# A change to a kernel

A Trainium2 kernel in Tile. Each change is traced through the code before it is run; then its result is given, and at the end why.

## The reference

~~~python
import jax, jax.numpy as jnp
from jax import lax
import numpy as np
D_MODEL = 2048
BATCH = 1
SEQ = 512
DEPTH = 2
DEC_BATCH = 8
DEC_SEQ = 1
PAST_LEN = 4096
PAGE_SIZE = 128
D_MIX = D_MODEL
CONV_WIDTH = D_MIX // 2
RET_WIDTH = D_MIX - CONV_WIDTH
CONV_K = 3
RET_HEADS = 4
RET_HEAD_DIM = RET_WIDTH // RET_HEADS
RET_CHUNK = 128
ROPE_BASE = 10000.0
PLE_DIM = 256
NORM_EPS = 1e-6
GN_EPS = 1e-6
IN_COLS = 4 * CONV_WIDTH + 4 * RET_WIDTH
kernel_name = "hybrid_conv_retention_decoder_step"
def rmsnorm(x, g):
    xf = x.astype(jnp.float32)
    y = xf * lax.rsqrt(jnp.mean(xf * xf, axis=-1, keepdims=True) + NORM_EPS)
    return (y * g.astype(jnp.float32)).astype(x.dtype)
def rope(x, pos):
    half = x.shape[-1] // 2
    inv = jnp.power(ROPE_BASE, -jnp.arange(half, dtype=jnp.float32) / half)
    ang = pos.astype(jnp.float32)[:, None] * inv[None, :]
    cos = jnp.cos(ang)[None, :, None, :]
    sin = jnp.sin(ang)[None, :, None, :]
    xf = x.astype(jnp.float32)
    x1, x2 = xf[..., :half], xf[..., half:]
    return jnp.concatenate([x1 * cos - x2 * sin, x1 * sin + x2 * cos], axis=-1)
def retention_log_gamma():
    return jnp.log1p(-jnp.exp2(-5.0 - jnp.arange(RET_HEADS, dtype=jnp.float32)))
def retention_chunk(S, q, k, v, log_gamma):
    L = q.shape[1]
    idx = jnp.arange(L, dtype=jnp.float32)
    diff = idx[:, None] - idx[None, :]
    decay = jnp.where(diff >= 0.0,
                      jnp.exp(log_gamma[:, None, None] * jnp.maximum(diff, 0.0)[None]),
                      0.0)
    scores = jnp.einsum('blhd,bmhd->bhlm', q, k) * decay[None]
    intra = jnp.einsum('bhlm,bmhe->blhe', scores, v)
    q_dec = jnp.exp(log_gamma[None, :] * (idx[:, None] + 1.0))
    inter = jnp.einsum('blhd,bhde->blhe', q, S) * q_dec[None, :, :, None]
    k_dec = jnp.exp(log_gamma[None, :] * (L - 1.0 - idx[:, None]))
    S_new = (jnp.exp(log_gamma * L)[None, :, None, None] * S
             + jnp.einsum('blhd,blhe->bhde', k * k_dec[None, :, :, None], v))
    return S_new, intra + inter
def retention(q, k, v, S0, log_gamma):
    B, L, H, Dk = q.shape
    C = RET_CHUNK if L % RET_CHUNK == 0 else L
    n = L // C
    def to_chunks(t):
        return t.reshape(B, n, C, H, t.shape[-1]).transpose(1, 0, 2, 3, 4)
    def step(S, qkv):
        qc, kc, vc = qkv
        return retention_chunk(S, qc, kc, vc, log_gamma)
    S_final, o = lax.scan(step, S0, (to_chunks(q), to_chunks(k), to_chunks(v)))
    o = o.transpose(1, 0, 2, 3, 4).reshape(B, L, H, v.shape[-1])
    return o, S_final
def short_conv(u, buf, w):
    L = u.shape[1]
    ext = jnp.concatenate([buf.astype(u.dtype), u], axis=1)
    y = w[0] * ext[:, 0:L]
    for j in range(1, CONV_K):
        y = y + w[j] * ext[:, j:j + L]
    return y, ext[:, -(CONV_K - 1):]
def split_projection(z):
    widths = [CONV_WIDTH] * 4 + [RET_WIDTH] * 4
    points = [int(s) for s in np.cumsum(widths)[:-1]]
    return jnp.split(z, points, axis=-1)
def trunk_layer(x, p_i, pos, conv_buf, ret_S, norm_g, w_in, conv_w, gn_g, w_out, w_pg, w_ple):
    Bsz, L, _ = x.shape
    h = rmsnorm(x, norm_g)
    z = h @ w_in
    b_c, c_c, x_c, g_c, q, k, v, g_r = split_projection(z)
    conv_y, new_buf = short_conv(c_c * x_c, conv_buf, conv_w)
    y_conv = b_c * conv_y * jax.nn.silu(g_c)
    q = rope(q.reshape(Bsz, L, RET_HEADS, RET_HEAD_DIM), pos)
    k = rope(k.reshape(Bsz, L, RET_HEADS, RET_HEAD_DIM), pos) * (RET_HEAD_DIM ** -0.5)
    v = v.reshape(Bsz, L, RET_HEADS, RET_HEAD_DIM).astype(jnp.float32)
    o, new_S = retention(q, k, v, ret_S.astype(jnp.float32), retention_log_gamma())
    mu = jnp.mean(o, axis=-1, keepdims=True)
    var = jnp.mean(jnp.square(o - mu), axis=-1, keepdims=True)
    o = ((o - mu) * lax.rsqrt(var + GN_EPS)).reshape(Bsz, L, RET_WIDTH)
    y_ret = (o * gn_g.astype(jnp.float32)).astype(x.dtype) * jax.nn.silu(g_r)
    x = x + jnp.concatenate([y_conv, y_ret], axis=-1) @ w_out
    x = x + jax.nn.sigmoid(x @ w_pg) * (p_i @ w_ple)
    return x, new_buf, new_S.astype(x.dtype)
def setup_inputs(seed: int = 0) -> dict:
    key = jax.random.key(seed)
    ks = jax.random.split(key, 16)
    f32 = jnp.float32
    return {
        "x_prompt": jax.random.normal(ks[0], (BATCH, SEQ, D_MODEL), f32),
        "x_sample": jax.random.normal(ks[1], (DEC_BATCH, DEC_SEQ, D_MODEL), f32),
        "state_conv": jax.random.normal(ks[2], (DEPTH, DEC_BATCH, CONV_K - 1, CONV_WIDTH), f32),
        "state_ret": 0.5 * jax.random.normal(ks[3], (DEPTH, DEC_BATCH, RET_HEADS, RET_HEAD_DIM, RET_HEAD_DIM), f32),
        "p_prompt": jax.random.normal(ks[4], (DEPTH, BATCH, SEQ, PLE_DIM), f32),
        "p_sample": jax.random.normal(ks[5], (DEPTH, DEC_BATCH, DEC_SEQ, PLE_DIM), f32),
        "norm_g": 1.0 + 0.02 * jax.random.normal(ks[6], (DEPTH, D_MODEL), f32),
        "w_in": jax.random.normal(ks[7], (DEPTH, D_MODEL, IN_COLS), f32) * D_MODEL ** -0.5,
        "conv_w": jax.random.normal(ks[8], (DEPTH, CONV_K, CONV_WIDTH), f32) * CONV_K ** -0.5,
        "gn_g": 1.0 + 0.02 * jax.random.normal(ks[9], (DEPTH, RET_WIDTH), f32),
        "w_out": jax.random.normal(ks[10], (DEPTH, D_MIX, D_MODEL), f32) * D_MIX ** -0.5,
        "w_pg": jax.random.normal(ks[11], (DEPTH, D_MODEL, D_MODEL), f32) * D_MODEL ** -0.5,
        "w_ple": jax.random.normal(ks[12], (DEPTH, PLE_DIM, D_MODEL), f32) * PLE_DIM ** -0.5,
        "final_g": 1.0 + 0.02 * jax.random.normal(ks[13], (D_MODEL,), f32),
    }
def reference(x_prompt, x_sample, state_conv, state_ret, p_prompt, p_sample,
              norm_g, w_in, conv_w, gn_g, w_out, w_pg, w_ple, final_g):
    pos_prompt = jnp.arange(SEQ, dtype=jnp.int32)
    pos_sample = PAST_LEN + jnp.arange(DEC_SEQ, dtype=jnp.int32)
    hp, hs = x_prompt, x_sample
    conv_p, ret_p, conv_s, ret_s = [], [], [], []
    for i in range(DEPTH):
        buf0 = jnp.zeros((BATCH, CONV_K - 1, CONV_WIDTH), x_prompt.dtype)
        S0 = jnp.zeros((BATCH, RET_HEADS, RET_HEAD_DIM, RET_HEAD_DIM), jnp.float32)
        hp, nb, nS = trunk_layer(hp, p_prompt[i], pos_prompt, buf0, S0,
                                 norm_g[i], w_in[i], conv_w[i], gn_g[i], w_out[i], w_pg[i], w_ple[i])
        conv_p.append(nb)
        ret_p.append(nS)
        hs, nb, nS = trunk_layer(hs, p_sample[i], pos_sample, state_conv[i], state_ret[i],
                                 norm_g[i], w_in[i], conv_w[i], gn_g[i], w_out[i], w_pg[i], w_ple[i])
        conv_s.append(nb)
        ret_s.append(nS)
    y_prompt = rmsnorm(hp, final_g)
    y_sample = rmsnorm(hs, final_g)
    return (y_prompt, y_sample, jnp.stack(conv_p), jnp.stack(ret_p), jnp.stack(conv_s), jnp.stack(ret_s))
_drawn_inputs = setup_inputs
def setup_inputs(seed=0):
    import zlib
    import numpy as np
    out = dict(_drawn_inputs(seed))
    spreads = {}
    factors = {'gn_g': 5.722, 'final_g': 2.753}
    for name, (base, spread) in spreads.items():
        noise = np.random.default_rng([zlib.crc32(name.encode()), seed]).standard_normal(out[name].shape)
        drawn = base * np.exp(spread * noise) if base else spread * noise
        out[name] = __import__('jax').numpy.asarray(drawn.astype(out[name].dtype))
    for name, factor in factors.items():
        out[name] = (out[name] * factor).astype(out[name].dtype)
    return out
~~~

## The kernel

This version passes the check below. Parts that the changes do not touch are left out, as marked.

~~~python
from contextlib import ExitStack
import concourse.bass as bass
import concourse.tile as tile
from concourse import mybir
from concourse._compat import with_exitstack
F32 = mybir.dt.float32
F32R = mybir.dt.float32r
AF = mybir.ActivationFunctionType
ALU = mybir.AluOpType
MUL, ADD, SUB = ALU.mult, ALU.add, ALU.subtract
P = 128
D = 2048
KT = D // P
DEPTH = 2
SEQ = 512
NS = 8
T = SEQ + NS
TH = T // 2
TF = 264
CW = 1024
CJ = CW // P
H = 4
HD = 256
# ... lines 24 to 30 stand in the diff
CHL = 3
# ... lines 32 to 50 stand in the diff
    return list(range(0, s, 2)) + list(range(1, s, 2)) + list(range(s, KT))
class Slots:
    def __init__(self, pool, n):
        self.pool = pool
        self.free = list(range(n))
        self.used = {}
        self.count = 0
    def get(self, dtype=F32):
        i = self.free.pop(0)
        self.count += 1
        t = self.pool.tile([P, T], dtype, tag=f"s{i}", name=f"slot{i}_{self.count}")
        self.used[id(t)] = (t, i)
        return t
    def getr(self):
        return self.get(F32R)
    def put(self, *slots):
# ... lines 67 to 86 stand in the diff
            self.count += 1
            self.freed[i : i + n] = [self.count] * n
class Banks:
    def __init__(self, pool, n):
        self.pool = pool
        self.free = list(range(n))
        self.used = {}
    def get(self, n=TH):
        i = self.free.pop(0)
        t = self.pool.tile([P, 512], F32, tag=f"g{i}", name="ps_g")[:, :n]
        self.used[id(t)] = (t, i)
        return t
    def put(self, *banks):
        for t in banks:
            self.free.append(self.used.pop(id(t))[1])
class Val:
    def __init__(self, done, ps=None, slot=None):
        self.finish, self.ps, self.slot = done, ps, slot
    def __iter__(self):
        if self.ps is None:
            yield slice(0, T), self.slot
        else:
            yield slice(0, TH), self.ps[0]
            yield slice(TH, T), self.ps[1]
    def done(self):
        if self.ps is None:
            self.finish(self.slot)
        else:
            self.finish(*self.ps)
# ... lines 116 to 122 stand in the diff
        t = self.x if n.start == 0 else self.y
        return t[:, :TH], t[:, TH:T]
@with_exitstack
def trunk_kernel(
    ctx: ExitStack,
    tc: tile.TileContext,
    xT, pT, wi, wo, wg, wp, fin, sconv, sret, vecs, cosT, sinT, dmask, ident_d,
    o_y, o_ys, o_yl, o_conv, o_retp, o_rets,
):
    nc = tc.nc
    V, S, G, PE, DMA = nc.vector, nc.scalar, nc.gpsimd, nc.tensor, nc.sync
    const = ctx.enter_context(tc.tile_pool(name="const", bufs=1))
    spool = ctx.enter_context(tc.tile_pool(name="slots", bufs=1))
    small = ctx.enter_context(tc.tile_pool(name="small", bufs=2))
    pg = ctx.enter_context(tc.tile_pool(name="pg", bufs=1, space=bass.MemoryType.PSUM))
    pr = ctx.enter_context(tc.tile_pool(name="pr", bufs=3, space=bass.MemoryType.PSUM))
# ... lines 139 to 145 stand in the diff
    def load(src):
        raw = raw_ring.get(src.shape[1] // P)
        DMA.dma_start(raw, src)
        return raw
    def split_w(raw, slot=False):
        n = raw.shape[1]
        hi, lo = (getr()[:, :n] if slot and not split_ring.fits(n // P) else split_ring.get(n // P) for _ in range(2))
        with tc.high_priority(offset=WPRIO):
            S.activation(hi, raw, AF.Copy)
            V.tensor_tensor(lo, raw, F(hi), SUB)
        return hi, lo
    def chunks(a, b, most=CH):
        n = (b - a + most - 1) // most
        e = [a + (b - a) * i // n for i in range(n + 1)] if n else [a]
        return list(zip(e, e[1:]))
    def parts(src, a, b, slot=False):
        raw = load(src[:, P * a : P * b])
        w = split_w(raw, slot)
        raw_ring.put(raw)
# ... lines 165 to 169 left out
    LEFT, RIGHT = slice(0, TH), slice(TH, T)
    def product(out, w, c, xs, start, stop, more=False):
        for i, (xh, xl) in enumerate(xs):
            m = slice(P * (c + i), P * (c + i) + P)
            mm3(out, w[0][:, m], w[1][:, m], xh, xl, start and i == 0, stop and i == len(xs) - 1, more)
    def at(ops, ks, n):
        return [ops[k].view(n) for k in ks]
    def acc(n):
        return [banks.get() for _ in range(n)]
    def aside():
        if later:
            later.pop(0)()
    def gemm(ops, src, s):
        ps = acc(2)
        ks = k_order(s)
        for a, b in chunks(0, KT):
            w = parts(src, a, b)
            for j in range(a, b):
                for h, n in enumerate((LEFT, RIGHT)):
# ... lines 189 to 199 stand in the diff
        def early(fn, *args):
            with tc.high_priority():
                fn(*args)
        def raws(src, first):
            w = raw_ring.get(q)
            for i, j in chunks(0, q, CHL):
                DMA.dma_start(w[:, P * i : P * j], src[:, P * (first + i) : P * (first + j)])
            return w
        def add(out, x, y, op):
            for i, j in chunks(0, q, CHA):
                n = slice(P * i, P * j)
                with tc.high_priority(offset=WPRIO):
                    V.tensor_tensor(out[:, n], x[:, n], y[:, n], op)
        def times(out, raw, xs, start, more):
            for i, j in chunks(0, q, CHS):
                w = split_w(raw[:, P * i : P * j])
                product(out, w, 0, xs[i:j], start and i == 0, j == q, more)
                split_ring.put(*w)
        def copy(out, ps):
            early(S.activation, out, ps, AF.Copy)
        def plus(out, x, y):
# ... lines 221 to 248 stand in the diff
            product(c, p1, 0, at(ops, range(i, j), RIGHT), first, last)
            product(a, p1, 0, at(ops, range(i, j), LEFT), False, last, True)
            split_ring.put(*p1)
            product(d, p0, 0, at(ops, range(i, j), LEFT), False, last, True)
            product(b, p0, 0, at(ops, range(i, j), RIGHT), False, last, True)
            split_ring.put(*p0)
        if c is not None:
            plus(z1[:, RIGHT], c, z1[:, RIGHT])
            banks.put(c)
        copy(z1[:, LEFT], a)
# ... lines 259 to 282 stand in the diff
        V.tensor_tensor(t12[:, RIGHT], f1[:, RIGHT], t12[:, LEFT], SUB)
        V.tensor_tensor(t34[:, LEFT], f1[:, RIGHT], f0[:, RIGHT], SUB)
# ... lines 285 to 302 stand in the diff
                V.tensor_tensor(lo, src[:, n], F(hi), SUB)
            else:
                S.activation(hi, src[:, n], AF.Identity, scale=g)
                V.scalar_tensor_tensor(lo, src[:, n], g, F(hi), MUL, SUB)
        if free_src:
            put(src)
        return op
    vec = const.tile([P, 160], F32, name="vec")
    def norm_g(l, k):
        return vec[:, 16 * l + k : 16 * l + k + 1]
# ... lines 313 to 324 left out
    ident = const.tile([P, P], F32, name="ident")
# ... lines 326 to 333 left out
    decay = const.tile([P, H, 3], F32, name="decay")
# ... lines 335 to 337 left out
    yc = dram.tile([DEPTH, CJ, P, T], F32, name="yc")
    x1s = dram.tile([DEPTH, KT, P, T], F32, name="x1s")
    x2s = dram.tile([DEPTH, KT, P, T], F32, name="x2s")
# ... lines 341 to 343 left out
    class Rms:
        def __init__(self):
            self.acc = get()
            self.n = 0
# ... lines 348 to 356 left out
        def root(self, n0=0, n1=T, ps=None):
# ... lines 358 to 361 left out
            for i, a in enumerate(starts):
# ... lines 363 to 369 left out
        def diagonal(self, r5p, n0=0, n1=T):
            dg = get()
            for i, a in enumerate(range(n0, n1, P)):
# ... lines 373 to 375 left out
        def spread(self, dg, n0=0, n1=T):
            rb = get()
            for a in range(n0, n1, SEQ):
                w = min(SEQ, n1 - a)
                ps = pr.tile([P, 512], F32, tag="r", name="ps_r2")
                PE.matmul(ps[:, :w], ones, dg[:, a : a + w], start=True, stop=True)
                S.activation(rb[:, a : a + w], ps[:, :w], AF.Copy)
            put(dg)
# ... lines 384 to 390 stand in the diff
        if b == 1:
            raw = raw_ring.get(3)
            DMA.dma_start(raw.rearrange("p (m n) -> p m n", n=P), wi[0, 0:3, :, :P].rearrange("m p n -> p m n"))
            DMA.dma_start(vec, vecs)
            x = get()
            for n in (LEFT, RIGHT):
                DMA.dma_start(x[:, n], xT[0, :, n])
            xs.append(x)
            w = split_w(raw)
            ws = [[t[:, P * m : P * m + P] for t in w] for m in range(3)]
        else:
            for i in range(max(b - a, 3)):
                if i < 3:
                    raws.append(load(wi[0, i, :, P * a : P * b]))
                if i < b - a:
                    x = get()
                    DMA.dma_start(x, xT[a + i])
                    xs.append(x)
# ... lines 409 to 435 stand in the diff
            DMA.dma_start(rc, cosT)
            DMA.dma_start(rs, sinT)
            with tc.high_priority():
# ... lines 439 to 445 left out
        def times(out, z, table):
            for n, v in z:
                V.tensor_tensor(out[:, n], v, table[:, n], MUL)
        def copied(ps):
            t = get()
            for n, v in zip((LEFT, RIGHT), ps):
                S.activation(t[:, n], v, AF.Copy)
            banks.put(*[v for v in ps if v is not over])
            return Val(put, slot=t)
        def rope(z0, z1):
            t1, t2, t3, t4 = get(), get(), get(), get()
            times(t1, z0, rc)
            times(t2, z0, rs)
            times(t3, z1, rs)
            times(t4, z1, rc)
            V.tensor_tensor(t1, t1, t3, SUB)
            V.tensor_tensor(t4, t4, t2, ADD)
            put(t2, t3)
            for z in (z0, z1):
                z.done()
            return [t1, t4]
        def silu(z):
            g = get()
            times(g, z, rb)
            z.done()
            S.activation(g, g, AF.Silu)
# ... lines 472 to 476 left out
        def sample_step(h, b):
            st, kb = get(), get()
            DMA.dma_start(st[:, :512], sret[l, h, b])
            DMA.dma_start(kb[:, :512], kq[l, h, b].rearrange("c d -> (c d)").partition_broadcast(P))
            S.activation(st[:, :512], st[:, :512], AF.Identity, scale=gam(h))
            k = kb[:, 256:512]
            for e in range(2):
                c = slice(256 * e, 256 * e + 256)
                V.scalar_tensor_tensor(st[:, c], k, vs[:, h, e, b : b + 1], st[:, c], MUL, ADD)
            DMA.dma_start(o_rets[l, h, b], st[:, :512])
            for e in range(2):
                c = slice(256 * e, 256 * e + 256)
# ... lines 489 to 513 stand in the diff
            return zs
        def aside_copy(h, i, tiles):
            for d, t in enumerate(tiles):
                DMA.dma_start(hs[l, h, i + d], t[:, :SEQ])
            put(*tiles)
        def retain(h):
            mt = 8 * h
            qks = small.tile([P, 4, 32], F32, tag="qks", name="qks")
            G.memset(qks, 0.0)
            if l == 0 and h == 0:
                q = rope(copied(first[0]), copied(first[1]))
            else:
                q = rope(*head(mt))
            for d in range(2):
# ... lines 528 to 534 stand in the diff
                S.activation(qks[:, 2 + d, :NS], kf[d][:, SEQ:T], AF.Copy)
            aside_copy(h, 2, kf)
            qkt = small.tile([P, 4, 32], F32, tag="qkt", name="qkt")
            V.transpose(qkt.rearrange("p a b -> p (a b)"), qks.rearrange("p a b -> p (a b)"))
            for g in range(4):
                DMA.dma_start(kq[l, h, :, :, 32 * g : 32 * g + 32], qkt[32 * g : 32 * g + NS])
            vf = []
            for e, z in enumerate(head(mt + 4)):
                t = z.slot if z.ps is None else copied(z.ps).slot
                V.scalar_tensor_tensor(vs[:, h, e, :], t[:, SEQ:T], 1.0 / 16, rb[:, SEQ:T], MUL, MUL)
                vf.append(t)
            aside_copy(h, 4, vf)
            todo.extend((h, b) for b in range(NS))
            gts = [silu(z) for z in head(mt + 6)]
            for e, gt in enumerate(gts):
                S.activation(gs[:, 2 * h + e], gt[:, SEQ:T], AF.Copy)
            aside_copy(h, 6, gts)
            later.extend(steps(h))
        def steps(h):
            e = {}
            def fetch(i, c):
                t = get()
                src = hs[l, h, i : i + 2, :, CK * c : CK * c + CK].rearrange("m p n -> p m n")
# ... lines 558 to 693 left out
            def s6():
                state(1)
                within(1)
# ... lines 697 to 703 stand in the diff
        r2 = get()
        V.tensor_tensor(r2, rb, rb, MUL)
        def again(src, k):
            x = get()
            DMA.dma_start(x, src[l, k])
            return x
        def retained(k):
            t = get()
            DMA.dma_start(t[:, :SEQ], ys[l, k])
            S.activation(t[:, SEQ:T], gs[:, k], AF.Copy)
            return t
# ... lines 715 to 730 stand in the diff
            times(u, zx, u)
            zx.done()
            S.activation(ncv[:, j, 0:2], u[:, SEQ - 2 : SEQ], AF.Copy)
            sv = ncv[:, j, 2:18].rearrange("p (b r) -> p b r", r=2)
            S.activation(sv[:, :, 0], scv[:, j, 1, :], AF.Copy)
            S.activation(sv[:, :, 1], u[:, SEQ:T], AF.Copy)
            t = get()
            S.activation(t, u, AF.Identity, scale=conv_w(l, 2, j))
            V.scalar_tensor_tensor(t[:, 1:SEQ], u[:, 0 : SEQ - 1], conv_w(l, 1, j), t[:, 1:SEQ], MUL, ADD)
            V.scalar_tensor_tensor(t[:, 2:SEQ], u[:, 0 : SEQ - 2], conv_w(l, 0, j), t[:, 2:SEQ], MUL, ADD)
            V.scalar_tensor_tensor(t[:, SEQ:T], scv[:, j, 1, :], conv_w(l, 1, j), t[:, SEQ:T], MUL, ADD)
# ... lines 742 to 794 stand in the diff
                z.done()
# ... lines 796 to 810 stand in the diff
            out = []
            for i in range(2):
                pe = get()
                for h, n in enumerate((LEFT, RIGHT)):
                    ps = pr.tile([P, 512], F32, tag="r", name="ps_p")
                    product(ps[:, :TH], w, 2 * i, at(pops, range(2), n), True, True)
                    S.activation(pe[:, n], ps[:, :TH], AF.Copy)
# ... lines 818 to 843 stand in the diff
                    S.activation(sg[:, n], v, AF.Sigmoid)
                z.done()
# ... lines 846 to 848 left out
                if l < DEPTH - 1 or m < SPILL:
                    DMA.dma_start(x2s[l, m + i], x)
# ... lines 851 to 862 stand in the diff
            wpl = parts(wp[l, m0 // 2], 0, 4)
            def wide(ps, n, xs, w, view):
                for i, (xh, xl) in enumerate(xs):
                    mm3(ps, xh[:, n], xl[:, n], view(w[0], i), view(w[1], i), i == 0 and w[2], i == len(xs) - 1 and w[3])
# ... lines 867 to 869 left out
            for i in range(tail):
                ps = pr.tile([P, 512], F32, tag="r", name="ps_p")
                product(ps[:, :TF], wpl, 2 * i, [(p.x[:, n0], p.y[:, n0]) for p in pops], True, True)
                pe = get()
                S.activation(pe[:, n0], ps[:, :TF], AF.Copy)
                pes.append(pe)
# ... lines 876 to 878 left out
            for j, n in enumerate(blocks):
                c = slice(PC * j, PC * j + PC)
                wide(ps_p[:, c], n, [(p.x, p.y) for p in pops], (*wpl, True, True), pe_view)
                for i in range(tail):
                    PE.transpose(ps_x[:, PC * j + P * i : PC * j + P * i + P], x2[m0 + i][:, n], ident)
            S.activation(pts[:, :512], ps_p, AF.Copy)
# ... lines 885 to 887 left out
            ws = [parts(wg[l, m0 + c // 4], c % 4 * 4, c % 4 * 4 + 4, True) for c in range(8)]
# ... lines 889 to 896 left out
            def update(x, pe, ps):
                sg = get()
                t = sg[:, : x.shape[-1]]
                S.activation(t, ps, AF.Sigmoid)
                banks.put(ps)
                V.tensor_tensor(t, t, pe, MUL)
                V.tensor_tensor(x, x, t, ADD)
                return sg, t
# ... lines 905 to 930 left out
            for j, n in enumerate(blocks):
                ps = banks.get(PC)
                for c, w in enumerate(ws):
                    xs = [(ops[2 * c + k].x, ops[2 * c + k].y) for k in range(2)]
# ... lines 935 to 955 left out
                if j == 0:
                    outputs(HEAD_OUTPUTS, KT)
                    V.tensor_tensor(few, few, rb[:, 256:TF].unsqueeze(1).broadcast_to([P, KT, NS]), MUL)
                    DMA.dma_start(o_ys, few)
            for j, n in enumerate(blocks):
                q = slice(j, j + 1)
                for g in range(0, m0, 4):
                    ps = pr.tile([P, 512], F32, tag="r", name="ps_y") if j and g else banks.get(512)
                    w = min(4, m0 - g)
                    for i in range(w):
                        PE.transpose(ps[:, P * i : P * i + P], x2[g + i][:, n], ident)
# ... lines 967 to 969 left out
                    else:
                        S.activation(o[:, : P * w], ps[:, : P * w], AF.Copy, scale=power[:, q])
                    if not (j and g):
                        banks.put(ps)
                    if w < 4:
                        c = slice(P * w, P * w + PC)
                        V.scalar_tensor_tensor(o[:, c], xts[:, PC * j : PC * j + PC], power[:, q], gain[:, :PC], MUL, MUL)
# ... lines 977 to 983 stand in the diff
    flat = osum.rearrange("p e h b -> p e (h b)")
    ps = pr.tile([P, 512], F32, tag="r", name="ps_sm")
# ... lines 986 to 989 left out
    for e in range(2):
        V.tensor_tensor(dl[:, e], flat[:, e], ps[:, :n], SUB)
    V.tensor_tensor(sq, dl, dl, MUL)
    ps = pr.tile([P, 512], F32, tag="r", name="ps_sv")
# ... lines 994 to 1001 left out
    for h in range(H):
# ... lines 1003 to 1005 left out
def kernel(**inputs):
# ... lines 1007 to 1014 left out
    def rows(w):
# ... lines 1016 to 1027 left out
    wi = tiles(a["w_in"])[:, order]
    mix = list(range(8, 16)) + list(range(8))
    wi = packed(wi, [h + c for h, c in zip(HEADS, CONVS)])
    wo = packed(tiles(a["w_out"])[:, :, :, mix], OUTS)
    wg = packed(tiles(a["w_pg"]), GATES)
# ... lines 1033 to 1035 left out
    xT = np.ascontiguousarray(np.concatenate([a["x_prompt"][0], a["x_sample"][:, 0]], 0).T).reshape(KT, P, T)
# ... lines 1037 to 1055 left out
    dmask = np.where(diff >= 0, np.exp(lg[:, None, None] * np.maximum(diff, 0)), 0.0).astype(f32)
# ... lines 1057 to 1062 left out
    args = {n: nc.dram_tensor(n, v.shape, F32, kind="ExternalInput").ap() for n, v in arrays.items()}
    args.update({n: nc.dram_tensor(n, s, F32, kind="ExternalOutput").ap() for n, s in outs.items()})
# ... lines 1065 to 1077 left out
~~~

## The check

Each version is built for the chip and then run in the instruction-level simulator with its race detector on. The run must end, and the outputs must be finite and agree with the reference within bounds. A version can fail by a data race, a semaphore race, a deadlock, NaN or inf, wrong values, a read of memory that it has not written, or a refusal by the build. The simulator fills memory that was never written with NaN and refuses most reads of bytes that still belong to an earlier tile. Tile gives a tile its slot at its first write; tiles of one tag take their slots in the order in which the code first writes them, while other ready work may be reordered; a deadlock over slots is found when the kernel is built.

## Change 1, to the kernel above

~~~diff
--- before.py
+++ after.py
@@ -24,7 +24,7 @@
 PLE = 256
 PAST = 4096
 EPS = 1e-6
-NSLOT = 74
+NSLOT = 75
 CH = 4
 CHS = 3
 CHA = 3
@@ -32,19 +32,23 @@
 CK = 256
 BUSY = 10**9
 HEAD_OUTPUTS = 8
-SPILL = 12
-SPILL_X = 0
-SPILL_Y = 0
-EARLY_OUT, EARLY_GATE, EARLY_NEXT = 7, 8, 10
+SPILL = 14
+SPILL_X = 14
+SPILL_Y = 7
+RESERVE_OUT = 8
+RESERVE_GATE = 8
+RESERVE_NEXT = 10
+MORE_HEAD, MORE_CONV, MORE_OUT, MORE_GATE = 2, 1, 2, 2
 ROOT = (0, 3)
 SPREAD = (0, 6)
-HEADS = [[0, 0, 0, 4, 6, 8, 8, 10, 8, 8, 8, 8, 8, 8, 8, 6], [4, 6, 6, 6, 6, 10, 8, 10, 10, 10, 10, 10, 10, 10, 10, 8]]
-CONVS = [[6, 8, 8, 14, 10, 14, 14, 14, 14, 14, 14, 14, 14, 14, 14, 4], [6, 10, 12, 14, 14, 14, 14, 14, 14, 14, 12, 14, 14, 14, 14, 4]]
-OUTS = [[0, 4, 8, 12, 14, 14, 14, 10], [0, 4, 8, 12, 14, 14, 14, 10]]
-GATES = [[2, 6, 4, 14, 14, 14, 10, 0], [2, 6, 6, 14, 14, 14, 12, 0]]
+HEADS = [[0, 0, 0, 4, 8, 12] + [14] * 10, [4, 8, 12] + [14] * 13]
+CONVS = [[14] * 2 + [16] * 14] * 2
+OUTS = [[4, 8, 12] + [16] * 5] * 2
+GATES = [[4, 8, 12] + [16] * 5, [4, 8, 12] + [14] * 4 + [0]]
 WPRIO = 20
 LATE = 0
-RAW, SPLIT = 36, 60
+RAW = 32
+SPLIT = 60
 def F(ap):
     return ap.bitcast(F32)
 def k_order(s):
@@ -67,20 +71,25 @@
         for t in slots:
             self.free.append(self.used.pop(id(t))[1])
 class Ring:
-    def __init__(self, pool, n, dtype, name):
+    def __init__(self, pool, n, dtype, name, step=1):
+        self.step = step
         self.mem = pool.tile([P, n * P], dtype, name=name)
         self.freed = [0] * n
         self.used = {}
         self.count = 0
+    def starts(self, n):
+        if self.step == 1:
+            return range(len(self.freed) - n + 1)
+        return range(0, len(self.freed) - n + 1, self.step if n > 4 else 4)
     def get(self, n):
-        _, i = min((max(self.freed[i : i + n]), i) for i in range(len(self.freed) - n + 1))
+        _, i = min((max(self.freed[i : i + n]), i) for i in self.starts(n))
         t = self.mem[:, P * i : P * (i + n)]
         assert max(self.freed[i : i + n]) < BUSY
         self.freed[i : i + n] = [BUSY] * n
         self.used[id(t)] = (t, i, n)
         return t
     def fits(self, n):
-        return min(max(self.freed[i : i + n]) for i in range(len(self.freed) - n + 1)) < BUSY
+        return min(max(self.freed[i : i + n]) for i in self.starts(n)) < BUSY
     def put(self, *parts):
         for t in parts:
             _, i, n = self.used.pop(id(t))
@@ -116,7 +125,7 @@
 class Op:
     def __init__(self, x, y, halves):
         self.x, self.y, self.halves = x, y, halves
-        self.slots = [x, y]
+        self.slots = [x] if y is None else [x, y]
     def view(self, n):
         if not self.halves:
             return self.x[:, n], self.y[:, n]
@@ -139,7 +148,7 @@
     dram = ctx.enter_context(tc.tile_pool(name="dram", bufs=1, space=bass.MemoryType.DRAM))
     slots = Slots(spool, NSLOT)
     get, getr, put = slots.get, slots.getr, slots.put
-    raw_ring = Ring(const, RAW, F32, "raw")
+    raw_ring = Ring(const, RAW, F32, "raw", 8)
     split_ring = Ring(const, SPLIT, F32R, "split")
     banks = Banks(pg, 5)
     later = []
@@ -189,11 +198,12 @@
                     product(ps[h], w, j - a, at(ops, ks[j : j + 1], n), j == 0, j == KT - 1)
             split_ring.put(*w)
         return Val(banks.put, ps=ps)
-    def strassen(ops, sums, src0, src1, s):
+    def strassen(x, src0, src1, s, step=None):
         q = s // 2
-        assert len(sums) >= q
+        ops = x.ops
         k1, k2 = at(ops, range(0, s, 2), LEFT), range(1, s, 2)
-        t1, t2, t3, t4 = ([t[i] for t in sums[:q]] for i in range(4))
+        t1, t2, t3, t4 = ([t[i] for t in x.sums[:q]] for i in range(4))
+        step = step or (lambda n: None)
         a, b, d = acc(3)
         c = banks.get() if s < KT else None
         z0, z1 = get(), get()
@@ -221,28 +231,35 @@
             early(V.tensor_tensor, out, x, y, ADD)
         w11 = raws(src0, 0)
         times(a, w11, k1, True, False)
+        step(1)
         copy(z0[:, LEFT], a)
         w21, w22 = raws(src1, 0), raws(src1, q)
         add(w11, w11, w21, SUB)
         add(w21, w21, w22, ADD)
         times(b, w21, t1, True, False)
+        step(2)
         copy(z1[:, RIGHT], b)
         add(w21, w22, w11, SUB)
         times(a, w21, t2, False, True)
+        step(3)
         copy(z0[:, RIGHT], a)
         w12 = raws(src0, q)
         add(w21, w12, w21, SUB)
-        times(d, w12, at(ops, k2, LEFT), True, False)
+        times(d, w12, at(ops, k2, LEFT), True, s == KT)
         raw_ring.put(w12)
+        step(4)
         aside()
         times(a, w11, t3, False, True)
         raw_ring.put(w11)
+        step(5)
         copy(z1[:, LEFT], a)
         plus(z1[:, RIGHT], z1[:, RIGHT], z1[:, LEFT])
         times(b, w21, at(ops, k2, RIGHT), False, True)
         raw_ring.put(w21)
+        step(6)
         times(a, w22, t4, False, True)
         raw_ring.put(w22)
+        step(7)
         for i, j in chunks(s, KT):
             first, last = i == s, j == KT
             p1, p0 = parts(src1, i, j), parts(src0, i, j)
@@ -259,24 +276,24 @@
         plus(z0[:, LEFT], d, z0[:, LEFT])
         plus(z0[:, RIGHT], b, z0[:, RIGHT])
         banks.put(a, d, b)
+        step(8)
         aside()
         return Val(put, slot=z0), Val(put, slot=z1)
-    def pair(ops, sums, src, m, s):
+    def pair(x, src, m, n, nxt=None):
+        s = x.rows[n]
+        last = n == len(x.rows) - 1 and nxt is not None
         if s:
-            return strassen(ops, sums, src[m], src[m + 1], s)
-        z0 = gemm(ops, src[m], s)
-        aside()
-        z1 = gemm(ops, src[m + 1], s)
-        aside()
-        return z0, z1
-    def release(ops, rest, sums=()):
-        for t in sums[max(rest, default=KT) // 2 :]:
-            put(*t[4])
-            t[4] = []
-        for k in range(0, min(rest, default=0), 2):
-            op = ops[k]
-            if op.halves and len(op.slots) == 2:
-                put(op.slots.pop())
+            z = strassen(x, src[m], src[m + 1], s, (lambda i: x.free(i, nxt)) if last else None)
+        else:
+            z0 = gemm(x.ops, src[m], s)
+            aside()
+            z1 = gemm(x.ops, src[m + 1], s)
+            aside()
+            z = z0, z1
+            if last:
+                x.free(8, nxt)
+        x.release(n + 1)
+        return z
     def operand_sums(f0, f1):
         t12, t34 = get(), get()
         V.tensor_tensor(t12[:, LEFT], f0[:, RIGHT], f0[:, LEFT], SUB)
@@ -285,18 +302,79 @@
         V.tensor_tensor(t34[:, RIGHT], f1[:, LEFT], t12[:, RIGHT], SUB)
         t12, t34 = split(t12), split(t34)
         return [t.view(n) for t in (t12, t34) for n in (LEFT, RIGHT)] + [t12.slots + t34.slots]
-    def free_ops(ops, sums):
-        for k in range(0, 2 * len(sums), 2):
-            put(*ops[k].slots)
-        for t in sums:
-            put(*t[4])
-        for k in range(KT):
-            if k % 2 or k >= 2 * len(sums):
-                put(*ops[k].slots)
-    def split(src, g=None, free_src=True, halves=False):
-        x, y = getr(), getr()
+    class Operands:
+        def __init__(self, rows, load, reserve=0, whole=False):
+            self.rows, self.load, self.reserve, self.whole = rows, load, reserve, whole
+            self.ops = [None] * KT
+            self.sums = []
+            self.ready = KT // 2 - 1
+            first = rows[0] // 2
+            self.todo = [(True, True)] * first + [(True, False)] * (KT // 2 - first)
+            self.todo = [(i, *t) for i, t in enumerate(self.todo)]
+            self.todo += [(i, False, True) for i in range(first, max(rows) // 2)]
+        def right(self, k, n=0):
+            return self.whole or min(self.rows[n:], default=0) <= k
+        def build(self):
+            i, plain, summed = self.todo.pop(0)
+            f = [self.load(k) for k in (2 * i, 2 * i + 1)]
+            if plain:
+                for j, k in enumerate((2 * i, 2 * i + 1)):
+                    halves = j == 0 and not self.whole and k < max(self.rows)
+                    self.ops[k] = split(f[j], free_src=False, halves=halves, right=not halves or self.right(k))
+            if summed:
+                self.sums.append(operand_sums(*f))
+            put(*f)
+        def fill(self, most=KT, reserve=None):
+            reserve = self.reserve if reserve is None else reserve
+            while self.todo and most and self.todo[0][0] < self.ready and len(slots.free) >= reserve + 6 + 3 * self.todo[0][2]:
+                self.build()
+                most -= 1
+        def finish(self):
+            self.ready = KT // 2
+            while self.todo and self.todo[0][1]:
+                self.build()
+        def release(self, n):
+            rest = self.rows[n:]
+            if not rest:
+                return
+            for t in self.sums[max(rest) // 2 :]:
+                put(*t[4])
+                t[4] = []
+            for k in range(0, KT, 2):
+                op = self.ops[k]
+                if op and op.halves and len(op.slots) == 2 and not self.right(k, n):
+                    put(op.slots.pop())
+        def free(self, i, nxt):
+            s = self.rows[-1]
+            if not self.whole:
+                for n in range(s // 2):
+                    x, y, t = self.ops[2 * n], self.ops[2 * n + 1], self.sums[n][4]
+                    if i == 1 and x.halves:
+                        put(*x.slots)
+                        x.slots = []
+                    if i == 3:
+                        put(*t[:2])
+                        del t[:2]
+                    if i == 6:
+                        put(*y.slots)
+                        y.slots = []
+                    if i == 7:
+                        put(*t)
+                        t.clear()
+            if i == 8:
+                self.drop()
+            nxt.fill()
+        def drop(self):
+            for op in self.ops:
+                put(*op.slots)
+                op.slots = []
+            for t in self.sums:
+                put(*t[4])
+                t[4] = []
+    def split(src, g=None, free_src=True, halves=False, right=True):
+        x, y = getr(), getr() if right else None
         op = Op(x, y, halves)
-        for n in (LEFT, RIGHT) if halves else (slice(0, T),):
+        for n in ((LEFT, RIGHT) if right else (LEFT,)) if halves else (slice(0, T),):
             hi, lo = op.view(n)
             if g is None:
                 S.activation(hi, src[:, n], AF.Copy)
@@ -384,7 +462,17 @@
             return rb
     over = pr.tile([P, 512], F32, tag="r", name="ps_r")[:, :TH]
     first = [acc(2), acc(2), acc(1) + [over]]
-    xs, ops = [], []
+    def scaled(src, l):
+        def load(k):
+            t = get()
+            DMA.dma_start(t, src[k])
+            S.activation(t, t, AF.Identity, scale=norm_g(l, k))
+            return t
+        return load
+    xs = []
+    X = Operands(HEADS[0][2:] + CONVS[0], scaled(xT, 0))
+    X.todo = [t for t in ((i, False, True) for i in range(max(X.rows) // 2))]
+    X.ready = KT // 2
     rms = Rms()
     for a, b in ((0, 1), (1, 4), (4, 8), (8, 12), (12, 16)):
         raws = []
@@ -409,27 +497,27 @@
             ws = [split_w(raw) for raw in raws]
             raw_ring.put(*raws)
         for k in range(a, b):
-            ops.append(split(xs[k], norm_g(0, k), free_src=False, halves=k % 2 == 0 and k < max(CONVS[0])))
+            X.ops[k] = split(xs[k], norm_g(0, k), free_src=False, halves=k % 2 == 0 and k < max(X.rows))
             for m in range(3):
                 for h, n in enumerate((LEFT, RIGHT)):
-                    product(first[m][h], ws[m], k - a, at(ops, [k], n), k == 0, k == KT - 1)
+                    product(first[m][h], ws[m], k - a, at(X.ops, [k], n), k == 0, k == KT - 1)
         if b == 1:
             raw_ring.put(raw)
             split_ring.put(*w)
             DMA.dma_start(ident, ident_d)
-            for h in range(H):
-                for n in range(2):
-                    DMA.dma_start(decay[:, h, n : n + 1], dmask[h, 0:1, 1 + P * n : 1 + P * n + P].rearrange("o p -> p o"))
-                DMA.dma_start(decay[:, h, 2:3], dmask[h, 0, CK : CK + 1].partition_broadcast(P))
         else:
             for w in ws:
                 split_ring.put(*w)
     for k in range(KT):
         rms.add(xs[k])
     put(*xs)
+    for h in range(H):
+        for n in range(2):
+            DMA.dma_start(decay[:, h, n : n + 1], dmask[h, 0:1, 1 + P * n : 1 + P * n + P].rearrange("o p -> p o"))
+        DMA.dma_start(decay[:, h, 2:3], dmask[h, 0, CK : CK + 1].partition_broadcast(P))
     for l in range(DEPTH):
         DMA.dma_start(scv, sconv[l])
-        y = [None] * KT
+        y = {}
         env = {}
         def prepare():
             rc, rs = get(), get()
@@ -489,25 +577,11 @@
                 V.tensor_tensor_reduce(k, st[:, c], kb[:, :256], 1.0, 0.0, MUL, ADD, osum[:, e, h, b : b + 1])
             put(st, kb)
         todo = []
-        sums = []
         res = xT if l == 0 else x2s[l - 1]
-        def more_sums(source, limit, n=2):
-            for i in range(len(sums), min(len(sums) + n, limit)):
-                sums.append(source(i))
-        def normed(i):
-            f = []
-            for k in (2 * i, 2 * i + 1):
-                t = get()
-                DMA.dma_start(t, res[k])
-                S.activation(t, t, AF.Identity, scale=norm_g(l, k))
-                f.append(t)
-            out = operand_sums(*f)
-            put(*f)
-            return out
+        skipped = 2 if l == 0 else 0
         def head(m):
-            zs = pair(ops, sums, wi[l], m, HEADS[l][m // 2])
-            release(ops, HEADS[l][m // 2 + 1 :] + CONVS[l], sums)
-            more_sums(normed, max(HEADS[l]) // 2)
+            zs = pair(X, wi[l], m, m // 2 - skipped)
+            X.fill(MORE_HEAD, 0)
             for _ in range(1 + m // 2 % 2):
                 if todo:
                     sample(*todo.pop(0))
@@ -528,7 +602,7 @@
                 S.activation(qks[:, d, :NS], q[d][:, SEQ:T], AF.Copy)
             aside_copy(h, 0, q)
             if l == 0 and h == 0:
-                kf = rope(copied(first[2]), gemm(ops, wi[l, mt + 3], 0))
+                kf = rope(copied(first[2]), gemm(X.ops, wi[l, mt + 3], 0))
             else:
                 kf = rope(*head(mt + 2))
             for d in range(2):
@@ -697,7 +771,7 @@
             def s7():
                 gate(1)
             return [s0, s1, s2, s3, s4, s5, s6, s7]
-        more_sums(normed, HEADS[l][0] // 2, HEADS[l][0] // 2)
+        X.fill(MORE_HEAD, 0)
         for h in range(H):
             retain(h)
         put(rc, rs)
@@ -715,16 +789,13 @@
         def mixer(k):
             if k < 8:
                 return retained(k)
-            return again(yc, k - 8) if k < 8 + SPILL_Y else y[k]
-        def out_op(k):
-            keep = 8 + SPILL_Y <= k < max(OUTS[l])
-            return split(mixer(k), free_src=not keep, halves=k % 2 == 0 and k < max(OUTS[l]))
+            return y.pop(k) if k in y else again(yc, k - 8)
+        O = Operands(OUTS[l], mixer, RESERVE_OUT)
         for j in range(CJ):
             mt = 32 + 4 * j
             if todo:
                 sample(*todo.pop(0))
-            zc, zx = pair(ops, sums, wi[l], mt, CONVS[l][2 * j])
-            release(ops, CONVS[l][2 * j + 1 :], sums)
+            zc, zx = pair(X, wi[l], mt, mt // 2 - skipped)
             u = get()
             times(u, zc, r2)
             zc.done()
@@ -742,53 +813,36 @@
             V.scalar_tensor_tensor(t[:, SEQ:T], scv[:, j, 0, :], conv_w(l, 0, j), t[:, SEQ:T], MUL, ADD)
             put(u)
             V.tensor_tensor(t, t, rb, MUL)
-            more_sums(normed, max(CONVS[l]) // 2, 1)
+            X.fill(MORE_CONV, 0)
             if todo:
                 sample(*todo.pop(0))
             if j == CJ - 1:
                 sample_norm(nc, small, pr, osum, onesd, half_neg, gs, lambda k: gn_g(l, k))
-            zg, zb = pair(ops, sums, wi[l], mt + 2, CONVS[l][2 * j + 1])
-            if j == CJ - 1:
-                nxt = [out_op(k) for k in range(EARLY_OUT)]
-            release(ops, CONVS[l][2 * j + 2 :], sums)
-            if j == CJ - 1:
-                free_ops(ops, sums)
+            zg, zb = pair(X, wi[l], mt + 2, mt // 2 + 1 - skipped, O)
             gt = silu(zg)
             V.tensor_tensor(t, t, gt, MUL)
             put(gt)
             times(t, zb, t)
             zb.done()
-            y[8 + j] = t
+            DMA.dma_start(yc[l, j], t)
             if j < SPILL_Y:
-                DMA.dma_start(yc[l, j], t)
                 put(t)
-            more_sums(normed, max(CONVS[l]) // 2, 1)
+            else:
+                y[8 + j] = t
+            X.fill(MORE_CONV, 0)
         DMA.dma_start(o_conv[l], ncv)
         put(rb, r2)
-        ops = nxt + [out_op(k) for k in range(EARLY_OUT, KT)]
-        sums = []
-        def mixed(i):
-            f = [mixer(k) for k in (2 * i, 2 * i + 1)]
-            out = operand_sums(*f)
-            put(*f)
-            return out
+        O.finish()
         tail = 2 if l == DEPTH - 1 else 0
-        most = max(GATES[l])
-        def gate_op(k):
-            src = again(x1s, k) if k < SPILL_X else x1[k]
-            return split(src, halves=k % 2 == 0 and k < most and not tail)
-        more_sums(mixed, OUTS[l][0] // 2, OUTS[l][0] // 2)
-        x1 = []
+        x1 = {}
+        def gate_in(k):
+            return x1.pop(k) if k in x1 else again(x1s, k)
+        Gt = Operands(GATES[l][: (KT - tail) // 2], gate_in, RESERVE_GATE, whole=bool(tail))
         for m in range(0, KT, 2):
             xs = [get(), get()]
             for i in range(2):
                 DMA.dma_start(xs[i], res[m + i])
-            zs = pair(ops, sums, wo[l], m, OUTS[l][m // 2])
-            if m == KT - 2:
-                nxt = [gate_op(k) for k in range(EARLY_GATE)]
-            release(ops, OUTS[l][m // 2 + 1 :], sums)
-            if m == KT - 2:
-                free_ops(ops, sums)
+            zs = pair(O, wo[l], m, m // 2, Gt)
             for i, (x, z) in enumerate(zip(xs, zs)):
                 for n, v in z:
                     V.tensor_tensor(x[:, n], v, x[:, n], ADD)
@@ -796,15 +850,15 @@
                 DMA.dma_start(x1s[l, m + i], x)
                 if m < SPILL_X:
                     put(x)
-            x1 += xs
-            more_sums(mixed, max(OUTS[l]) // 2)
+                else:
+                    x1[m + i] = x
+            O.fill(MORE_OUT, 0)
         pops = []
         for k in range(2):
             t = get()
             DMA.dma_start(t, pT[l, k])
             pops.append(split(t))
-        ops = nxt + [gate_op(k) for k in range(EARLY_GATE, KT)]
-        sums = []
+        Gt.finish()
         rms = Rms()
         def embed(m):
             w = parts(wp[l, m // 2], 0, 4)
@@ -818,26 +872,20 @@
                 out.append(pe)
             split_ring.put(*w)
             return out
-        def gated(i):
-            f = again(x1s, 2 * i), again(x1s, 2 * i + 1)
-            out = operand_sums(*f)
-            put(*f)
-            return out
-        def next_op(k):
-            src = again(x2s, k) if k < SPILL else x2[k]
-            return split(src, norm_g(l + 1, k), halves=k % 2 == 0 and k < max(CONVS[l + 1]))
-        more_sums(gated, GATES[l][0] // 2, GATES[l][0] // 2)
-        x2 = []
+        x2 = {}
+        def next_in(k):
+            if k not in x2:
+                return scaled(x2s[l], l + 1)(k)
+            t = x2.pop(k)
+            S.activation(t, t, AF.Identity, scale=norm_g(l + 1, k))
+            return t
+        X = None if tail else Operands(HEADS[l + 1] + CONVS[l + 1], next_in, RESERVE_NEXT)
         for m in range(0, KT - tail, 2):
             pes, xs = embed(m), [again(x1s, m), again(x1s, m + 1)]
-            zs = pair(ops, sums, wg[l], m, GATES[l][m // 2])
+            zs = pair(Gt, wg[l], m, m // 2, X)
             if m == KT - 2:
-                nxt = [next_op(k) for k in range(EARLY_NEXT)]
-            release(ops, GATES[l][m // 2 + 1 :], sums)
-            if m == KT - 2:
-                free_ops(ops, sums)
                 put(*pops[0].slots, *pops[1].slots)
-            more_sums(gated, most // 2)
+            Gt.fill(MORE_GATE, 0)
             for i, (pe, z) in enumerate(zip(pes, zs)):
                 x, sg = xs[i], get()
                 for n, v in z:
@@ -851,12 +899,14 @@
                 rms.add(x)
                 if m < SPILL:
                     put(x)
-            x2 += xs
+                else:
+                    x2[m + i] = x
         if tail:
-            for t in sums:
+            for t in Gt.sums:
                 put(*t[4])
-            x2[:SPILL] = [again(x2s, k) for k in range(SPILL)]
-            x2 += [again(x1s, KT - tail), again(x1s, KT - 1)]
+            ops = Gt.ops
+            x2.update({k: again(x2s, k) for k in range(KT - tail) if k not in x2})
+            x2.update({k: again(x1s, k) for k in range(KT - tail, KT)})
             m0, n0 = KT - tail, slice(0, TF)
             blocks = [slice(a, a + P) for a in range(TF, T, P)]
             PC = tail * P
@@ -977,7 +1027,7 @@
                     DMA.dma_start(o_yl[j, :, P * g : P * g + 512], o[:, :512])
                     put(o)
         if l < DEPTH - 1:
-            ops = nxt + [next_op(k) for k in range(EARLY_NEXT, KT)]
+            X.finish()
 def sample_norm(nc, small, pr, osum, onesd, half_neg, gs, gn):
     V, G, PE = nc.vector, nc.gpsimd, nc.tensor
     n = H * NS
~~~

### Trace

1. The hunks, in order.
 - Constants: NSLOT 74→75, RAW 36→32, SPILL 12→14, SPILL_X 14, SPILL_Y 7. The RESERVE_* and MORE_* names are new, and so are the HEADS/CONVS/OUTS/GATES values, which now reach 16.
 - `Ring` gains `step` and `starts`; raw_ring uses step 8.
 - `Op` may have `y` None.
 - `strassen` takes an `Operands` object and calls `step(1..8)`; the `more` flag of bank `d` is now `s == KT`; the assert on sums is gone.
 - `pair` frees into `nxt`; `release` and `free_ops` go.
 - New class `Operands`; `split` gains `right`.
 - Layer 0 start: `scaled`, and `X` with a shortened `todo`; the decay loads move later.
 - Head loop: `normed` is replaced by `X.fill`.
 - Mixer: `y` becomes a dict and `yc` is always written.
 - Out and gate phases: `O`, `Gt`, and dicts `x1`, `x2`.
 - Next layer: `next_in`, a new `X`, `X.finish()`.
 - Tail: `x2` is filled from `x2s` and `x1s`.

2. Space. A slot is 520·4 = 2080 B. Slots grow by 2080 B and raw shrinks by 4·512 = 2048 B, so the net is +32 B per partition. The three large parts are 75·2080 = 156000, 32·512 = 16384 and 60·512 = 30720, together 203104 B. The Trainium skill (SBUF page) gives about 208 KiB usable, 212992 B. The declarations of the other const and small tiles are partly left out, so the total cannot be formed. Growth is one 32 B unit.

3. Raw ring. Do four q = 8 buffers fit? In `strassen`, w11, w21, w22 and w12 are live together. `starts(8)` gives 0, 8, 16, 24, exactly four places. With q = 7 the starts are the same four. Three buffers of 4 in the first loads use step 4. The `parts` of the tail loop come after all four are put. Closed by `range(0, len(self.freed) - n + 1, self.step if n > 4 else 4)`.

4. s = 16. `chunks(16, 16)` has n = 0, `e = [16]`, and the zip is empty, so no tail product runs. `c` is None and its use is guarded. `d` gets one product with `start` true and stop at j == q. What `more` does inside `mm3` is in left-out lines; `d` has no later accumulation in this case.

5. Early frees in `free`. Even LEFT operands are read only by `times(a, w11, k1, ...)`, before step(1). t1 and t2 end before step(3), and `t[:2]` is the pair of `t12` slots. Odd operands end with `times(b, w21, at(ops, k2, RIGHT), ...)`, before step(6). t4 ends before step(7). Even RIGHT halves with k < s are never read. `x.slots = []`, `del t[:2]` and `t.clear()` prevent a second put. No tile is put before its last use.

6. Indices in layer 0. `X.rows` has 14 + 16 = 30 entries. `head(4)` uses 2−2 = 0, `head(30)` uses 13, and conv j = 0 uses 16−2 = 14. The last is 60//2+1−2 = 29, the final row, and it takes `nxt = O`. These agree with `HEADS[0][2:] + CONVS[0]`.

7. Are enough sums ready in layer 0? Fills give 2 before the heads, then 4, 6 and 8 after indices 0, 1 and 2. The needs are 0, 2, 4, 6, 7. At the fill after index 2 the counted use is 26 operand slots, 24 sum slots, three tables and two results, 55 of 75. The slots held by the asides are in left-out lines, so this is not closed exactly. `build` for a sum peaks at 2+2+2−1+2 = 7 slots, and the guard asks for 9.

8. Out phase. `O.todo` starts with 2 summed pairs (OUTS first = 4). `ready = 7` holds back pair 7 until `finish`, since y[15] is not complete earlier. `mixer(k)` pops y[15] once at the plain build and later reloads `yc`, which is now written for every j by `DMA.dma_start(yc[l, j], t)`. `y` and `l` are still this layer's at each such call. The same holds for `gate_in` with `x1s`, written for every m. Both close.

9. The new `X` for layer 1 is made in iteration l = 0: `X = ... Operands(HEADS[l + 1] + CONVS[l + 1], next_in, RESERVE_NEXT)`. Its rows are [4, 8, 12, 14, ...] with maximum 16, so `first = 2`. The list `todo` is (0,T,T), (1,T,T), (2..7,T,F), then (2..7,F,T). Which of these are built while l = 0? `fill` inside `free` stops at i = 7, because `self.todo[0][0] < self.ready` with ready = 7. The entries (2,F,T) onward stand behind it. `X.finish()` sets ready = 8 but loops only `while self.todo and self.todo[0][1]`, so it stops at the first (2,F,T). No `fill` follows in that iteration. Six summed entries remain for l = 1 on any slot count.

10. What do they load? In iteration l = 1, `X.fill(MORE_HEAD, 0)` runs before `retain(0)` and calls `self.load(k)`, that is `next_in(4)` and `next_in(5)`. The body is `if k not in x2: return scaled(x2s[l], l + 1)(k)`. Is `l` bound at definition? It is not a parameter or default of `next_in`. It is the variable of `for l in range(DEPTH)` in `trunk_kernel`, read when the call happens, so it is 1 here. `x2` is still layer 0's dict: keys 14 and 15 were popped by the plain build of pair 7, and smaller keys never entered because `m < SPILL` puts them. Every k takes the branch, and the source is `x2s[1]` with `norm_g(2, k)`. The right ones would be `x2s[0]` and `norm_g(1, k)`.

11. Who writes `x2s[1, 4]` before this? The only printed writer is `DMA.dma_start(x2s[l, m + i], x)` in the gate loop, which for l = 1 runs after all the heads, convolutions and out products of layer 1. Layer 0 wrote only `x2s[0, ...]`. The replaced `normed` read `res[k]`, with `res = x2s[l - 1]`, which was correct. The new DMA reads never-written DRAM bytes, NaN in the simulator. ScalarE would scale them, and `operand_sums` would feed them to the layer 1 head whose s is 8. Are the sums unused until then, hiding this? Row 1 needs 4 sums and takes `sums[:4]`, so entries 2 and 3 are read.

12. Do guards avoid the build? Only fewer than 9 free slots would stop `fill`. The sums would then be too few for row 1 with no assert left, and the products would miss terms. Neither way is correct.

13. Tail. `x2.update` covers 0..13 from `x2s[1]`, written since m < 14, and 14 and 15 from `x1s`. The printed uses index by k, and other uses are in left-out lines. `X` is None there, and `last` stays false.

14. Weighing. Layer 0 shows no fault in the printed lines, apart from slot counts that cannot be totalled. The late-bound `l` in `next_in` is certain on every schedule. The first fault met is the read of `x2s[1]` before any write. The wrong norm column alone would give wrong values but comes second. The forecast is failure by a read of never-written memory, which may be reported as NaN.

Verdict before the run: it reads memory that it has not written, or goes out of bounds (chance of passing: 4 in 100).

### Result

The version produced NaN or inf.

~~~text
NonfiniteError: x2s_90 has 66560 nan elements, 100%
~~~

## Trying a fix

Steps 9 to 11 found this fault. `x2s_90` is likely the DRAM tile `x2s`; 66560 = 128·520 elements is one whole `[P, T]` read, so 100% NaN fits the unwritten `x2s[1, 4]`. The repair must bind layer 0's `l` and `x2` when `next_in` is defined.

~~~diff
--- before.py
+++ after.py
@@ -874,5 +874,5 @@
             return out
         x2 = {}
-        def next_in(k):
+        def next_in(k, l=l, x2=x2):
             if k not in x2:
                 return scaled(x2s[l], l + 1)(k)
~~~

Deferred sums now load `x2s[0]`, written for every m, with `norm_g(1, k)`. `mixer` and `gate_in` are called only within their own iteration. Slot requests keep their number and order, and the failing version reached simulation, so the build is unlikely to refuse. What remains is a fault hidden behind the NaN: too few sums at a `fill` guard, the changed `more` flag, or left-out lines. Passing is the likelier outcome. Chance of passing: 86 in 100.

The patched version gave wrong values.

~~~text
output 0 (1, 512, 2048): relative error 3.528e-02 (under 2e-2 is asked for); farthest at (0, 456, 1130): -4.212856292724609 for -1.7625986337661743
output 1 (8, 1, 2048): relative error 4.318e-02 (under 2e-2 is asked for); farthest at (5, 0, 787): -2.1363422870635986 for -3.773244619369507
output 2 (2, 1, 2, 1024): relative error 1.511e-06 (under 2e-2 is asked for); farthest at (1, 0, 1, 1003): -1.2280240058898926 for -1.2280374765396118
output 3 (2, 1, 4, 256, 256): relative error 1.470e-06 (under 2e-2 is asked for); farthest at (1, 0, 3, 95, 147): -0.04732539504766464 for -0.047331664711236954
output 4 (2, 8, 2, 1024): relative error 9.834e-07 (under 2e-2 is asked for); farthest at (1, 2, 1, 526): 5.453049182891846 for 5.453062534332275
[cut]
~~~

### A second try, on top of the first

The first fault is gone and one that it hid now shows: the NaN is cured, and outputs 2 to 4 agree. Outputs 0 and 1 fail at 3.528e-02 and 4.318e-02; the message is cut after output 4. Layer 1's gates differ by `whole`, so `release` returns no operand slots. After row 2 the slots are 32 operands, 24 for six sums, 4 of `pops`, 2 each of `pes`, `xs` and `zs`, and likely 1 of `rms`: 67 of 75. Eight are free, and `Gt.fill(MORE_GATE, 0)` wants nine. The seventh sum is never built, while rows of 14 take `sums[:7]`; slicing hides the lack, and terms drop out. `Gt.fill` has to run after the update loop returns its slots; lowering the shared guard would alter every phase.

~~~diff
--- before.py
+++ after.py
@@ -886,5 +886,4 @@
             if m == KT - 2:
                 put(*pops[0].slots, *pops[1].slots)
-            Gt.fill(MORE_GATE, 0)
             for i, (pe, z) in enumerate(zip(pes, zs)):
                 x, sg = xs[i], get()
@@ -902,4 +901,5 @@
                 else:
                     x2[m + i] = x
+            Gt.fill(MORE_GATE, 0)
         if tail:
             for t in Gt.sums:
~~~

After row 2's update loop the two results, embeddings and residual tiles are likely returned, so about 14 slots are free against nine, and the seventh sum is built. Row 3 then starts with about 10 free and takes six, leaving four for its updates. The tail returns all sums, so its space is unchanged. The risks are a slot held in left-out lines and a different slot rotation; neither outweighs the closed count. Chance of passing: 88 in 100.

The patched version passed the check.

The pass confirms both causes as far as the simulator goes; the patched version was not run on a chip. It cures both faults. It gives up tracing the gate sums before the updates, in both layers, since both run the moved line. The first try's "must bind" is too strong for `x2`, which is not rebound until the last `X.fill` is over. The second's "has to run after" is too: reserve -2 at that call asks for seven slots, the build's peak, and eight were counted free (not run). `strassen` still lacks its assert on sums.

## Why change 1 failed

Two rules decide. First, Python reads a closure's variable when the closure is called, and `X.finish()` leaves summed entries queued past the end of the iteration. Before the change `normed` was made and called in one iteration and read `res[k]`, so no callback outlived its `l`.

Second, a guarded fill that declines leaves its consumer short unless a later fill makes it up in time, and then something has to notice. Slicing a Python list past its end raises nothing, so `strassen` runs with fewer operands than weight blocks and omits their products. Every slot there is written and in order, and with the one sum missing here nothing in the check but the values told. Before the change `more_sums` built without asking for free slots, and `assert len(sums) >= q` guarded the rest.

A chip would be harmed too (not run): the first fault builds sums from stale DRAM bytes under the wrong gain, and the second leaves out terms of layer 1's gate products, so the outputs are wrong even where every byte is finite.

The trace in hindsight. The forecast was right about the first failure: steps 9 to 11 decided it. Step 4's "`d` gets one product" holds for the one `times` call but not for calls of `product`: with q = 8 and `CHS = 3`, `chunks(0, 8, 3)` makes three, only the first with start and only the last with stop. Step 12 saw the second rule, that a declining guard leaves too few sums with no assert, but applied it to row 1 of layer 1's heads, where the agreement of outputs 2 to 4 after the first try shows that the build was made. The trace never counted the slots of layer 1's gate rows, where it bites; step 13 looked only at the tail's indices. The patched version's pass settles that step 7's fills suffice in layer 0 and that `more` in step 4 does no harm to the values.

To carry over. When a change turns eager loads into deferred callbacks made inside a Python loop, list each name that the callback reads and the loop rebinds, and work out its value when the last queued call runs, including entries carried over to the next iteration. Where a guard may decline such a call, count the free slots at each call and compare what was built with what the next consumer takes.
